# A change to a kernel

A Trainium2 kernel in raw Bass. Each change is traced through the code before it is run; then its result is given, and at the end why.

## The inputs

From the reference program:

~~~python
D_MODEL = 1024
BATCH = 1
SEQ = 256
DEPTH = 2
DEC_BATCH = 8
DEC_SEQ = 4
PAST_LEN = 2048
PAGE_SIZE = 128
MIX = D_MODEL
HEAD_DIM = 64
A_W = MIX // 4
B_W = (3 * MIX) // 8
C_W = MIX - A_W - B_W
A_DK = HEAD_DIM
A_DV = HEAD_DIM
A_HEADS = A_W // A_DV
B_BD = HEAD_DIM
B_BLOCKS = B_W // B_BD
C_DK = HEAD_DIM
C_DV = HEAD_DIM
C_HEADS = C_W // C_DV
LRU_C = 8.0
CONV_W = 4
CHUNK = 64
DN_CONV_CH = 2 * C_HEADS * C_DK + C_W
IN_SPLITS = (A_HEADS * A_DK, A_HEADS * A_DK, A_W, A_W, B_W, B_W,
             C_HEADS * C_DK, C_HEADS * C_DK, C_W, C_W, C_HEADS, C_HEADS)
N_IN = sum(IN_SPLITS)
PEER_HEADS = 8
PEER_DQ = 128
PEER_NKEYS = 128
PEER_TOPK = 16
PEER_N = PEER_NKEYS * PEER_NKEYS
PEER_BLOCK = 256
EPS = 1e-6
kernel_name = 'hymba_hgrn2_rglru_gdn_peer_step'
~~~

## The kernel

This version passes the check below. Parts that the changes do not touch are left out, as marked.

~~~python
from contextlib import ExitStack, contextmanager
import concourse.bass as bass
from concourse import mybir
F32 = mybir.dt.float32
BF16 = mybir.dt.bfloat16
F32R = mybir.dt.float32r
U32 = mybir.dt.uint32
ALU = mybir.AluOpType
ACT = mybir.ActivationFunctionType
AX = mybir.AxisListType.X
ds = bass.ds
P = 128
D = 1024
KD = D // P
DEPTH = 2
NP = 256
NB, NS = 8, 4
NT = NP + NB * NS
EPS = 1e-6
HD = 64
CONV = 4
A_PAIRS, B_TILES, C_PAIRS = 2, 3, 3
C_HEADS = 6
HEADS, NKEYS, TOPK = 8, 128, 16
RING = 3
PARTS = 3
IN_TILES = 26
SECTIONS = (3, 4, 2, 5, 0, 1)
# ... lines 29 to 32 left out
T_IN = 0
T_BETA = T_IN + IN_TILES
T_LOCAL0 = T_BETA + 1
T_GATE = T_LOCAL0 + LOCAL_T[0]
T_LOCAL1 = T_GATE + 1
T_HGRN = T_LOCAL1 + LOCAL_T[1]
T_OUT = T_HGRN + HGRN_T
T_QUERY = T_OUT + KD
# ... lines 41 to 46 stand in the diff
SIGM_Z = [2, 3]
GELU_Z = [11, 12, 13]
# ... lines 49 to 54 left out
SW = NP + NB * SS
SMALL = {}
_at = 0
# ... lines 58 to 64 stand in the diff
SMALL_W = _at
MIXC = {}
_at = 0
for _name, _n in (("block_ones", P), ("levels", 7 * P), ("tri", P), ("tri_s", 32), ("neg", P), ("neg_s", 32),
                  ("batch_cols", NB * 32), ("batch_rows", NB), ("block_rows", P // 8),
                  ("head_sum", 6 * 12), ("head_spread", 6 * P)):
# ... lines 71 to 77 stand in the diff
                  ("p_dc", 9 * 3), ("s_dc", 9 * NB * 3)):
    OUTS[_name] = (_at, _at + _n)
# ... lines 80 to 84 left out
    def __init__(self, eng, sem, base=0):
        self.eng, self.sem, self.base, self.n = eng, sem, base, 0
# ... lines 87 to 90 left out
class Steps:
    def __init__(self, eng, sem):
        self.eng, self.sem, self.n = eng, sem, 0
# ... lines 94 to 97 left out
    def wait(self, n):
        self.eng.wait_ge(self.sem, n)
# ... lines 100 to 102 left out
class Area:
    def __init__(self, tensor, at=0):
        self.tensor, self.at = tensor, at
    def take(self, *shape, dtype=None):
        n = 1
        for s in shape:
            n *= s
        ap = self.tensor[:, self.at:self.at + n]
        self.at += n
        assert self.at <= self.tensor.shape[1]
        if dtype is not None:
            ap = ap.bitcast(dtype)
        names = "abcd"[:len(shape)]
        if len(shape) > 1:
            ap = ap.rearrange(f"p ({' '.join(names)}) -> p {' '.join(names)}", **dict(zip(names, shape)))
        return ap
def spread(ap, axis, n):
    ap = ap.unsqueeze(axis)
    shape = list(ap.shape)
    shape[axis] = n
    return ap.broadcast_to(shape)
def batched(ap):
    return ap.rearrange("p k (b s) -> p k b s", b=NB)
@contextmanager
def signals(nc, names):
    with ExitStack() as ctx:
        sems = {n: ctx.enter_context(nc.semaphore(n)) for n in names.split()}
        yield sems
        for s in sems.values():
            nc.sync.sem_clear(s)
        nc.all_engine_barrier()
class Memory:
    def __init__(self, nc, ctx):
        def sb(name, shape, dtype=F32):
            return ctx.enter_context(nc.sbuf_tensor(name, shape, dtype))
# ... lines 138 to 140 left out
        self.keep = sb("keep", [P, KEEP_W])
        self.small = sb("small", [P, SMALL_W])
        self.mod = sb("mod", [P, 6 * KD, 1 + NB])
        self.gain = sb("gain", [P, 2, KD, 1 + NB])
# ... lines 145 to 158 stand in the diff
        self.mixc = a.take(MIXC_W)
        self.zact = a.take(14, NT)
        self.tok = a.take(3, 2 * C_HEADS)
# ... lines 162 to 168 left out
        self.after_local = a.at
        self.xb = a.take(B_TILES, XW)
# ... lines 171 to 178 stand in the diff
        self.best = t.take(2 * HEADS, TOPK)
        self.besti = t.take(2 * HEADS, TOPK, dtype=U32)
        self.bestf = t.take(2 * HEADS, TOPK)
        self.pos = t.take(HEADS * TOPK, dtype=U32)
# ... lines 183 to 188 stand in the diff
        return self.mixc[:, MIXC[name][0]:MIXC[name][1]]
    def out(self, name):
        return self.outs[:, OUTS[name][0]:OUTS[name][1]]
    def tile(self, n):
        return self.ring[:, n % RING, :].rearrange("p (k n) -> p k n", k=KD)
    def wait_tile(self, eng, n):
# ... lines 195 to 202 left out
def load_many(eng, m, stream, l, first, end):
    turns = (end - first) // RING
# ... lines 205 to 210 left out
def scale_shift(steps, m, which, ready):
# ... lines 212 to 214 left out
    at = product(0)
    for k in range(KD):
        hs = m.h[:, k, NP:NT].rearrange("p (b s) -> p b s", b=NB)
        steps.wait(at)
        gained = steps(v.tensor_tensor(hs, hs, spread(m.gain[:, which, k, 1:], 2, NS), ALU.mult))
        v.tensor_scalar(m.h[:, k, 0:NP], m.h[:, k, 0:NP], m.gain[:, which, k, 0:1], m.mod[:, shift + k, 0:1],
                        ALU.mult, ALU.add).then_inc(ready, 1)
        if k + 1 < KD:
            at = product(k + 1)
# ... lines 224 to 236 stand in the diff
    act.activation(m.square[:, k, :], m.x[:, k, :], ACT.Square).then_inc(ready, 1)
def sum_column(pe, m, k, out):
    return pe.matmul(out, m.ones, m.square[:, k, :], start=(k == 0), stop=(k == KD - 1))
def root_of_mean(act, m, sums):
    return act.activation(m.rms[:, :], sums, ACT.Sqrt, bias=m.eps, scale=1.0 / D)
# ... lines 242 to 250 left out
    eng.activation(m.parts[:, q % PARTS, 0, :], half_tile(m, t, half), ACT.Copy).then_inc(s["hi_ready"], 1)
def split_low(eng, m, s, first, g, j, half):
    t, q = first + j, 2 * j + half
    eng.wait_ge(s["hi_ready"], g * 2 * RING + (q + 1))
    eng.tensor_tensor(m.parts[:, q % PARTS, 1, :], half_tile(m, t, half), m.parts[:, q % PARTS, 0, :].bitcast(F32),
                      ALU.subtract).then_inc(m.done[t % RING] if half else s["lo_ready"], 1)
def wait_low(eng, m, s, first, g, j, half):
    t = first + j
    if half:
        eng.wait_ge(m.done[t % RING], g + (t // RING + 1))
    else:
# ... lines 262 to 274 stand in the diff
        for k in range(KD // 2):
            kk = half * KD // 2 + k
# ... lines 277 to 287 stand in the diff
def ada_product(pe, m, k, tile, ps):
    for j in range(4):
        mm = pe.matmul(ps[32 * j:32 * j + 32, 0:2 * P], m.cond[:, k, :], tile[:, 2 * P * j:2 * P * (j + 1)],
                       start=(k == 0), stop=(k == KD - 1))
# ... lines 292 to 294 left out
    for half in range(2):
        out = ps[:, 2 * P + 36 * half:2 * P + 36 * (half + 1)].rearrange("p (j c) -> p j c", j=4)
        mm = pe.matmul(out, rows[:, half * P:(half + 1) * P], corner, start=True, stop=True)
# ... lines 298 to 310 left out
def norm_gain(link, m, which, norm=None):
# ... lines 312 to 314 left out
def setup_block(nc, m, stream, x_in, c_in, keep_in):
    names = ("cond_loaded keep_loaded x_loaded cond_ready step squares_ready sums_ready root_ready rows_ready rows_out "
             "cols_ready cols_out")
    with signals(nc, names) as s, signals(nc, "ada_loaded0 ada_loaded1 ada_loaded2 ada_loaded3") as loaded, \
            nc.psum_tensor("ps_first", [P, 2, 512], F32) as ps, nc.psum_tensor("ps_sum", [P, 512], F32) as ps_sum, \
# ... lines 320 to 322 left out
        rows = Area(m.big, 2 * KD * D).take(2, 2 * P)
        first = KD * SECTIONS.index(0)
# ... lines 325 to 377 left out
def project_block(nc, m, l, hr, stream, small_in, mixc_in, state_in):
    names = ("small_loaded mixc_loaded states_loaded "
             "h_ready step z_out pads_ready hi_ready lo_ready parts_used h_hi h_lo")
    with signals(nc, names) as s, nc.psum_tensor("ps_z", [P, 4, 512], F32) as ps_z, \
            nc.psum_tensor("ps_tok", [P, 512], F32) as tok_ps, nc.Block() as block:
# ... lines 383 to 394 left out
            act.sem_inc(s["parts_used"], PARTS)
# ... lines 396 to 435 left out
        def _(v):
            steps = Steps(v, s["step"])
            def low(k):
                v.wait_ge(s["h_hi"], k + 1)
                v.tensor_tensor(hr[:, 1, k, :], m.h[:, k, :], hr[:, 0, k, :].bitcast(F32), ALU.subtract).then_inc(s["h_lo"], 1)
# ... lines 441 to 450 left out
        @block.tensor
        def _(pe):
# ... lines 453 to 459 stand in the diff
                for k in range(KD):
                    mm = pe.matmul(tok_ps[0:b - a, 12 * t:12 * t + 12], m.h[:, k, a:b], w[:, k, 0:12],
                                   start=(k == 0), stop=(k == KD - 1))
            mm.then_inc(m.done[T_BETA % RING], 1)
def local_block(nc, m, l, stream, ps_mod):
# ... lines 465 to 467 left out
    with signals(nc, names) as s, nc.psum_tensor("ps_q", [P, 6, 512], F32) as ps, nc.Block() as block:
# ... lines 469 to 487 left out
        rows = f.take(2 * P)
# ... lines 489 to 653 left out
def hgrn_block(nc, m, l, stream, ps_mod):
    C = 8
    BLOCKS = NP // C
# ... lines 657 to 661 left out
    with signals(nc, names) as s, nc.psum_tensor("ps_sums", [P, 3, 512], F32) as ps_sums, \
            nc.psum_tensor("ps_outer", [P, 4, 512], F32) as ps_outer, nc.Block() as block:
        f = Area(m.big, m.after_local)
        lb = f.take(A_PAIRS)
# ... lines 666 to 672 stand in the diff
        qt = f.take(A_PAIRS, NT)
# ... lines 674 to 681 left out
        after = f.take(A_PAIRS, BLOCKS, HD)
# ... lines 683 to 849 left out
            link(ve.tensor_scalar(lb, lb, m.par("lb_on"), None, ALU.mult))
# ... lines 851 to 919 left out
def delta_block(nc, m, l):
# ... lines 921 to 925 left out
    with signals(nc, names) as s, nc.psum_tensor("ps_1", [P, 1024], F32) as ps1, \
            nc.psum_tensor("ps_2", [P, 1024], F32) as ps2, nc.psum_tensor("ps_3", [P, 1024], F32) as ps3, \
            nc.psum_tensor("ps_4", [P, 1024], F32) as ps4, nc.Block() as block:
# ... lines 929 to 952 left out
        state = f.take(C_PAIRS, HD)
# ... lines 954 to 1208 left out
def output_block(nc, m, l, hr, stream, small_out, state_out):
# ... lines 1210 to 1213 left out
    HALF = KD // 2
    with signals(nc, names) as s, nc.psum_tensor("ps_w", [P, 8, 512], F32) as ps, nc.Block() as block:
        f = Area(m.big, m.free)
        sq = f.take(5, NT)
        tmp = f.take(KD, NB * NS)
# ... lines 1219 to 1228 left out
        def _(act):
# ... lines 1230 to 1232 left out
            act.activation(norm, ps[0:12, 4, 0:NT], ACT.Sqrt, bias=m.eps[0:12, :], scale=1.0 / HD).then_inc(s["root_ready"], 1)
            for k in range(KD):
                act.wait_ge(s["x_ready"], 2 * k + 2)
                square_column(act, m, k, s["squares2"])
            act.wait_ge(s["sums2"], 1)
# ... lines 1238 to 1244 stand in the diff
                    act.wait_ge(s["query_ready"], i + 1)
                else:
                    m.wait_done(act, T_QUERY + KD - 1)
                act.activation(m.query[:, h, :], ps[:, h, 0:NT], ACT.Copy).then_inc(s["query_out"], 1)
        @block.vector
        def _(v):
# ... lines 1251 to 1253 left out
            def gated(n):
                t = tiles[n]
                gate = m.zact[:, 6 + t, :] if t < 2 else m.zact[:, 11 + t - 5, :]
# ... lines 1257 to 1266 left out
            steps = Steps(v, s["step"])
# ... lines 1268 to 1273 left out
            v.wait_ge(s["x_ready"], 2 * KD)
            v.wait_ge(s["root2"], 1)
            inverse = steps(v.reciprocal(m.rms[:, :], m.rms[:, :]))
            steps.wait(inverse)
            for k in scale_shift(steps, m, 1, s["h_ready"]):
                pass
# ... lines 1280 to 1286 stand in the diff
            def half_product(half, first, end):
                for i in range(first, end):
# ... lines 1289 to 1328 left out
            for k in range(KD):
# ... lines 1330 to 1332 left out
                for i in range(HEADS):
                    h = (i + 1) % HEADS
                    mm = pe.matmul(ps[:, h, 0:NT], m.ring[:, t % RING, h * P:(h + 1) * P], m.h[:, k, :],
                                   start=(k == 0), stop=(k == KD - 1))
                    if k == KD - 1 and i < HEADS - 1:
# ... lines 1338 to 1348 stand in the diff
        def _(sp):
            load_many(sp, m, stream, l, T_U + RING, T_V + RING)
        @block.tensor
# ... lines 1352 to 1369 stand in the diff
            act.sem_inc(s["act_out"], RING)
# ... lines 1371 to 1381 stand in the diff
                gelu(g, j)
                split_high(act, m, s, T_U, g, j + 2, 1)
# ... lines 1384 to 1387 left out
            scores(1)
            tile(0, 0)
# ... lines 1390 to 1398 stand in the diff
        def _(pool):
# ... lines 1400 to 1421 stand in the diff
                link(v.tensor_tensor(c, spread(b[:, 0, :, :], 3, TOPK), spread(b[:, 1, :, :], 2, TOPK), ALU.add))
                score = m.sel[r, 2, tt, :].rearrange("p (h k) -> p h k", h=HEADS)
# ... lines 1424 to 1431 stand in the diff
                    link(v.tensor_copy(m.posf[r, :], m.posp[r, :]))
                    link(v.tensor_tensor(m.hit[r, :, :], spread(m.posf[r, :], 2, TOPK), spread(m.iota[r, 0:TOPK], 1, HEADS * TOPK),
                                         ALU.is_equal))
                    keys = m.bestf[r, side * HEADS:(side + 1) * HEADS, :]
# ... lines 1436 to 1461 stand in the diff
                act.activation(second[:, g, :, :], second[:, g, :, :], ACT.Square).then_inc(s["square_ready"], 1)
                act.wait_ge(s["square_ready"], q)
                act.activation(second[:, g, :, :], second[:, g, :, :], ACT.Relu, bias=m.ones[:, 0:1], scale=-1.0).then_inc(
# ... lines 1465 to 1469 left out
        def _(pe):
            pe.sem_inc(s["gate_ps"], SETS)
            for kind in range(3):
# ... lines 1473 to 1480 stand in the diff
                    pe.wait_ge(s["weighted"], i * SETS + (g + 1))
                    pe.wait_ge(s["second_ready"], i * SETS + (g + 1))
                    for c in range(GROUP):
                        if c % 2 == 0:
                            pe.wait_ge(s["first_ready"], i * (TURN // 2) + (g * GROUP // 2 + c // 2 + 1))
# ... lines 1486 to 1488 left out
        def _(pool):
            pool.wait_ge(s["turned_out"], 3)
            with pool.Fori(0, TURNS) as i:
                for g in range(SETS):
                    pool.wait_ge(s["gate_ps"], i * SETS + (g + 1))
                    pool.tensor_tensor(second[:, g, :, :], spread(m.iota, 1, GROUP),
                                       spread(selT[:, 1, ds(i * TURN + g * GROUP, GROUP)], 2, P),
                                       ALU.subtract).then_inc(s["distance_ready"], 1)
# ... lines 1497 to 1506 stand in the diff
                set_ = g % SETS
                v.wait_ge(s["gate_ps"], i * SETS + (g + 1))
# ... lines 1509 to 1517 left out
                v.tensor_tensor(a, a, ps_g[:, g, :, :].rearrange("p t e -> p e t"), ALU.mult).then_inc(s["weighted"], 1)
# ... lines 1519 to 1523 left out
            for g in range(SETS):
# ... lines 1525 to 1549 stand in the diff
                    hi, lo = part(m, 2 * j + half, 0), part(m, 2 * j + half, 1)
                    pe.wait_ge(s["hi_ready"], g * 2 * RING + (2 * j + half + 1))
                    for side in range(2):
# ... lines 1553 to 1571 stand in the diff
            act.sem_inc(s["parts_used"], PARTS)
            def tile(g, j):
                act.wait_ge(s["parts_used"], g * 2 * RING + (2 * j + PARTS - 2))
# ... lines 1575 to 1595 stand in the diff
            v.memset(zeros[:, :], 0.0).then_inc(s["zeroed"], 1)
# ... lines 1597 to 1607 stand in the diff
    with signals(nc, "y_ready saved") as s, nc.Block() as block:
# ... lines 1609 to 1614 left out
        def _(sp):
            for q in range(4):
                k = slice(2 * q, 2 * q + 2)
# ... lines 1618 to 1624 stand in the diff
        with nc.Fori(0, DEPTH) as l:
            with nc.sbuf_tensor("x_parts", [P, 2, KD, NT], F32R) as hr:
                project_block(nc, m, l, hr, stream, small_in, mixc_in, state_in)
            with nc.psum_tensor("ps_mod", [P, 512], F32) as ps_mod:
# ... lines 1629 to 1639 stand in the diff
        final_block(nc, m, y_out)
def host_layout(a):
# ... lines 1642 to 1646 left out
    stream = np.zeros((DEPTH, TILES, P, D), f)
    for n, section in enumerate(SECTIONS):
        rows = a["w_ada"].reshape(DEPTH, KD, P, 6, D)[:, :, :, section]
# ... lines 1650 to 1653 left out
    gate = stream[:, T_GATE].reshape(DEPTH, P, 8, P)
    for g, name in enumerate(("lru_wa", "lru_wx")):
        for t in range(B_TILES):
            for r in range(2):
                rows = slice(r * HD, (r + 1) * HD)
# ... lines 1659 to 1664 left out
    small = np.zeros((DEPTH, P, SMALL_W), f)
    def put(name, value):
        small[:, :, SMALL[name][0]:SMALL[name][1]] = value
# ... lines 1668 to 1672 left out
    first = np.concatenate([bias[0][:, :2 * KD], feat(a["norm1_g"])[0]], 1)
# ... lines 1674 to 1683 left out
    put("a_log", a["dn_A_log"][:, None, :])
    put("dt_bias", a["dn_dt_bias"][:, None, :])
# ... lines 1686 to 1691 stand in the diff
        put(name, a[key].reshape(DEPTH, NB, CONV - 1, n, P).transpose(0, 4, 3, 1, 2).reshape(DEPTH, P, -1))
    mixc = np.zeros((P, MIXC_W), f)
# ... lines 1694 to 1710 left out
    for n in range(6):
        for r in range(2):
# ... lines 1713 to 1725 stand in the diff
def host_outputs(r):
    import numpy as np
# ... lines 1728 to 1753 left out
~~~

## The check

Each version is built for the chip and then run in the instruction-level simulator with its race detector on. The run must end, and the outputs must be finite and agree with the reference within bounds. A version can fail by a data race, a semaphore race, a deadlock, NaN or inf, wrong values, a read of memory that it has not written, or a refusal by the build. The simulator fills memory that was never written with NaN and refuses most reads of bytes that still belong to an earlier tile.

## Change 1, to the kernel above

~~~diff
--- before.py
+++ after.py
@@ -41,6 +41,8 @@
 T_U = T_QUERY + KD
 T_V = T_U + NKEYS
 TILES = T_V + NKEYS
+TOPK_TILES = 90
+BIG = 36736
 OUT_K = (2, 3, 4, 0, 1, 5, 6, 7)
 SILU_Z = [0, 1, 6, 7, 23, 24, 25]
 PLAIN_Z = [4, 5, 8, 9, 10, 14, 15, 16, 17, 18, 19, 20, 21, 22]
@@ -58,7 +60,7 @@
 for _name, _n in (("norm1", KD), ("norm2", KD), ("b_ada", 6 * KD), ("lru_w", B_TILES * CONV), ("lru_b", B_TILES),
                   ("dn_w", 9 * CONV), ("ba", B_TILES), ("bx", B_TILES), ("lru_L", B_TILES), ("a_norm", 1),
                   ("dn_norm", 1), ("a_log", C_HEADS), ("dt_bias", C_HEADS), ("final", KD), ("lb", DEPTH * A_PAIRS),
-                  ("lb_on", 1), ("keys", NKEYS), ("lru_h", B_TILES * NB),
+                  ("lb_on", 1), ("keys", NKEYS), ("row_base", 2), ("lru_h", B_TILES * NB),
                   ("lru_conv", B_TILES * NB * (CONV - 1)), ("dn_conv", 9 * NB * (CONV - 1))):
     SMALL[_name] = (_at, _at + _n)
     _at += _n
@@ -71,7 +73,11 @@
     MIXC[_name] = (_at, _at + _n)
     _at += _n
 MIXC_W = _at
-KEEP_W = 3 * P + 1 + 3 * KD
+NSAMP = NB * NS
+FOLD = P // NSAMP
+SLOTS = HEADS * TOPK // FOLD
+KEEP_W = 3 * P + 1 + 3 * KD + NSAMP
+TOPK_GROUPS = ((0, P), (P, P), (NP, NSAMP))
 OUTS = {}
 _at = 0
 for _name, _n in (("p_h", B_TILES), ("s_h", B_TILES * NB), ("p_lc", B_TILES * 3), ("s_lc", B_TILES * NB * 3),
@@ -145,14 +151,15 @@
         self.cond = sb("cond", [P, KD, COND])
         self.rms = sb("rms", [P, NT])
         self.sel = sb("sel", [P, 3, 3, HEADS * TOPK])
-        self.big = sb("big", [P, NKEYS * NT])
-        self.act = self.big[:, :].rearrange("p (e t) -> p e t", t=NT)
+        self.big = sb("big", [P, BIG])
+        self.act = self.big[:, 0:NKEYS * NP].rearrange("p (e t) -> p e t", t=NP)
         self.ident = self.keep[:, 0:P]
         self.ones = self.keep[:, P:2 * P]
         self.iota = self.keep[:, 2 * P:3 * P]
         self.eps = self.keep[:, 3 * P:3 * P + 1]
         self.first_bias = self.keep[:, 3 * P + 1:3 * P + 1 + 2 * KD]
-        self.first_norm = self.keep[:, 3 * P + 1 + 2 * KD:KEEP_W]
+        self.first_norm = self.keep[:, 3 * P + 1 + 2 * KD:3 * P + 1 + 3 * KD]
+        self.folded = self.keep[:, 3 * P + 1 + 3 * KD:KEEP_W]
         self.loaded = [ctx.enter_context(nc.semaphore(f"tile_loaded{i}")) for i in range(RING)]
         self.done = [ctx.enter_context(nc.semaphore(f"tile_done{i}")) for i in range(RING)]
         a = Area(self.big)
@@ -171,8 +178,8 @@
         self.xc = a.take(9, XW)
         self.square = a.take(KD, NT)
         self.free = a.at
-        self.h = Area(self.big, NKEYS * NT - KD * NT).take(KD, NT)
-        t = Area(self.big, 80 * NT)
+        self.h = Area(self.big, BIG - KD * NT).take(KD, NT)
+        t = Area(self.big, TOPK_TILES * NP)
         self.query = t.take(HEADS, NT)
         self.score = t.take(3, 2 * HEADS, NKEYS)
         self.cand = t.take(HEADS, TOPK * TOPK)
@@ -183,6 +190,13 @@
         self.posp = t.take(HEADS * TOPK, dtype=U32)
         self.posf = t.take(HEADS * TOPK)
         self.hit = t.take(HEADS * TOPK, TOPK)
+        t = Area(self.big, NKEYS * NP)
+        self.rows = t.take(2, D)
+        self.tokens = t.take(D)
+        self.u_row = t.take(SLOTS, dtype=U32)
+        self.v_row = t.take(SLOTS, dtype=U32)
+        self.weight = t.take(SLOTS)
+        self.dot = t.take(SLOTS)
     def par(self, name):
         return self.small[:, SMALL[name][0]:SMALL[name][1]]
     def mix(self, name):
@@ -224,13 +238,15 @@
         steps.wait(gained)
         v.tensor_tensor(hs, hs, spread(m.mod[:, shift + k, 1:], 2, NS), ALU.add).then_inc(ready, 1)
         yield k
+def residual_prompt(v, m, which, k, psum, ready):
+    gate = (3 * which + 2) * KD + k
+    v.scalar_tensor_tensor(m.x[:, k, 0:NP], psum, m.mod[:, gate, 0:1], m.x[:, k, 0:NP], ALU.mult, ALU.add).then_inc(ready, 1)
 def residual(steps, m, which, k, psum, tmp, ready):
     v, gate = steps.eng, (3 * which + 2) * KD + k
     t = tmp[:, k, :].rearrange("p (b s) -> p b s", b=NB)
     gated = steps(v.tensor_tensor(t, psum[:, NP:NT].rearrange("p (b s) -> p b s", b=NB),
                                   spread(m.mod[:, gate, 1:], 2, NS), ALU.mult))
-    v.scalar_tensor_tensor(m.x[:, k, 0:NP], psum[:, 0:NP], m.mod[:, gate, 0:1], m.x[:, k, 0:NP],
-                           ALU.mult, ALU.add).then_inc(ready, 1)
+    residual_prompt(v, m, which, k, psum[:, 0:NP], ready)
     steps.wait(gated)
     v.tensor_tensor(m.x[:, k, NP:NT], m.x[:, k, NP:NT], tmp[:, k, :], ALU.add).then_inc(ready, 1)
 def square_column(act, m, k, ready):
@@ -262,13 +278,17 @@
         eng.wait_ge(s["lo_ready"], g * RING + (j + 1))
 def each_tile(eng, first, end, body):
     assert first % RING == 0
-    turns = end // RING
-    with eng.Fori(first // RING, turns) as g:
+    start, turns = first // RING, end // RING
+    if turns - start == 1:
         for j in range(RING):
-            body(g, j)
+            body(start, j)
+    elif turns > start:
+        with eng.Fori(start, turns) as g:
+            for j in range(RING):
+                body(g, j)
     for n in range(turns * RING, end):
         body(turns, n % RING)
-def split_product(pe, m, s, first, g, j, hr, out, columns=None):
+def split_product(pe, m, s, first, g, j, hr, out, tokens, columns=None):
     for half in range(2):
         hi, lo = part(m, 2 * j + half, 0), part(m, 2 * j + half, 1)
         pe.wait_ge(s["hi_ready"], g * 2 * RING + (2 * j + half + 1))
@@ -277,11 +297,11 @@
             if columns is not None:
                 pe.wait_ge(columns, kk + 1)
             for side in range(2):
-                pe.matmul(out, hi[:, k, :], hr[:, side, kk, :], start=(kk + side == 0), stop=False)
+                pe.matmul(out, hi[:, k, :], hr[:, side, kk, 0:tokens], start=(kk + side == 0), stop=False)
         wait_low(pe, m, s, first, g, j, half)
         for k in range(KD // 2):
             kk = half * KD // 2 + k
-            mm = pe.matmul(out, lo[:, k, :], hr[:, 0, kk, :], start=False, stop=(kk == KD - 1))
+            mm = pe.matmul(out, lo[:, k, :], hr[:, 0, kk, 0:tokens], start=False, stop=(kk == KD - 1))
         mm.then_inc(s["parts_used"], 1)
 def ada_index(i):
     return T_LOCAL0 + i if i < LOCAL_T[0] else T_LOCAL1 + i - LOCAL_T[0]
@@ -453,7 +473,7 @@
             for n in range(IN_TILES):
                 if n >= 4:
                     pe.wait_ge(s["z_out"], n - 3)
-                split_product(pe, m, s, T_IN, 0, n, hr, ps_z[:, n % 4, 0:NT], s["h_lo"] if n == 0 else None)
+                split_product(pe, m, s, T_IN, 0, n, hr, ps_z[:, n % 4, 0:NT], NT, s["h_lo"] if n == 0 else None)
             m.wait_tile(pe, T_BETA)
             w = m.tile(T_BETA)
             for t, (a, b) in enumerate(((0, 128), (128, 256), (256, 288))):
@@ -666,7 +686,7 @@
         omlb = f.take(A_PAIRS)
         gate = [None] + [f.take(A_PAIRS, NT) for _ in range(1, C)]
         key = f.take(A_PAIRS, NT)
-        q = f.take(A_PAIRS, NT)
+        q = m.zact[:, 9:11, :]
         start0 = f.take(A_PAIRS, NT)
         start1 = f.take(A_PAIRS, NT)
         since = f.take(A_PAIRS, NT)
@@ -1238,7 +1258,7 @@
             root_of_mean(act, m, ps[:, 0, 0:NT]).then_inc(s["root2"], 1)
             for k in range(KD):
                 act.wait_ge(s["h_ready"], 2 * k + 2)
-                act.activation(hr[:, 0, k, :], m.h[:, k, :], ACT.Copy).then_inc(s["h_hi"], 1)
+                act.activation(hr[:, 0, k, :], m.h[:, k, 0:NP], ACT.Copy).then_inc(s["h_hi"], 1)
             for i in range(HEADS):
                 h = (i + 1) % HEADS
                 if i < HEADS - 1:
@@ -1280,7 +1300,7 @@
             v.wait_ge(s["h_ready"], 2 * KD)
             for k in range(KD):
                 v.wait_ge(s["h_hi"], k + 1)
-                last = steps(v.tensor_tensor(hr[:, 1, k, :], m.h[:, k, :], hr[:, 0, k, :].bitcast(F32), ALU.subtract))
+                last = steps(v.tensor_tensor(hr[:, 1, k, :], m.h[:, k, 0:NP], hr[:, 0, k, :].bitcast(F32), ALU.subtract))
             steps.wait(last)
         @block.tensor
         def _(pe):
@@ -1338,11 +1358,8 @@
                         mm.then_inc(s["query_ready"], 1)
                 mm.then_inc(m.done[t % RING], 1)
 def experts_block(nc, m, l, hr, stream):
-    TT = 96
-    TURNS = NKEYS // RING
-    HALF = TURNS * 5 // 8
-    assert HALF * RING <= 80
-    names = "step score_ps score_out found act_out hi_ready lo_ready parts_used"
+    assert TOPK_TILES % RING == 0
+    names = "step score_ps score_out found act_out hi_ready lo_ready parts_used tokens_ps tokens_out folded"
     with signals(nc, names) as s, nc.psum_tensor("ps_s", [P, 2048], F32) as ps_s, \
             nc.psum_tensor("ps_u", [P, RING, 512], F32) as ps_u, nc.Block() as block:
         @block.sync
@@ -1352,18 +1369,24 @@
         def _(pe):
             def tile(g, j):
                 pe.wait_ge(s["act_out"], g * RING + (j + 1))
-                split_product(pe, m, s, T_U, g, j, hr, ps_u[:, j, 0:NT])
+                split_product(pe, m, s, T_U, g, j, hr, ps_u[:, j, 0:NP], NP)
             assert RING == 3
-            for tt in range(3):
+            for tt, (t0, n) in enumerate(TOPK_GROUPS):
                 if tt:
                     pe.wait_ge(s["score_out"], tt)
                 for h in range(HEADS):
                     for side in range(2):
                         r, c = side * 64, (side * HEADS + h) * NKEYS
-                        mm = pe.matmul(ps_s[0:TT, c:c + NKEYS], m.query[r:r + 64, h, tt * TT:(tt + 1) * TT],
+                        mm = pe.matmul(ps_s[0:n, c:c + NKEYS], m.query[r:r + 64, h, t0:t0 + n],
                                        m.par("keys")[r:r + 64, :], start=True, stop=True)
                 mm.then_inc(s["score_ps"], 1)
                 tile(0, tt)
+            pe.wait_ge(s["score_out"], 3)
+            for k in range(KD):
+                for q in range(FOLD):
+                    mm = pe.matmul(ps_s[q * NSAMP:(q + 1) * NSAMP, k * P:(k + 1) * P], m.h[:, k, NP:NT], m.ident,
+                                   start=True, stop=True)
+            mm.then_inc(s["tokens_ps"], 1)
             each_tile(pe, RING, NKEYS, tile)
         @block.scalar
         def _(act):
@@ -1371,11 +1394,12 @@
             act.sem_inc(s["parts_used"], PARTS)
             def scores(tt):
                 act.wait_ge(s["score_ps"], tt + 1)
-                act.activation(m.score[0:TT, tt, :, :].rearrange("p a b -> p (a b)"), ps_s[0:TT, :], ACT.Copy).then_inc(
+                n = TOPK_GROUPS[tt][1]
+                act.activation(m.score[0:n, tt, :, :].rearrange("p a b -> p (a b)"), ps_s[0:n, :], ACT.Copy).then_inc(
                     s["score_out"], 1)
             def gelu(g, j):
                 act.wait_ge(s["parts_used"], g * 2 * RING + (2 * (j + 1) + PARTS))
-                act.activation(m.act[:, ds(g * RING + j, 1), :].squeeze(1), ps_u[:, j, 0:NT],
+                act.activation(m.act[:, ds(g * RING + j, 1), :].squeeze(1), ps_u[:, j, 0:NP],
                                ACT.Gelu_apprx_tanh).then_inc(s["act_out"], 1)
             def tile(g, j):
                 split_high(act, m, s, T_U, g, j + 2, 0)
@@ -1390,9 +1414,11 @@
             scores(2)
             tile(0, 1)
             tile(0, 2)
-            each_tile(act, RING, HALF * RING, tile)
+            each_tile(act, RING, TOPK_TILES, tile)
             act.wait_ge(s["found"], 3)
-            each_tile(act, HALF * RING, NKEYS - 2, tile)
+            act.wait_ge(s["tokens_ps"], 1)
+            act.activation(m.tokens, ps_s[:, 0:D], ACT.Copy).then_inc(s["tokens_out"], 1)
+            each_tile(act, TOPK_TILES, NKEYS - 2, tile)
             for n in (NKEYS - 2, NKEYS - 1):
                 gelu(n // RING, n % RING)
         @block.gpsimd
@@ -1400,22 +1426,24 @@
             def tile(g, j):
                 for half in range(2):
                     split_low(pool, m, s, T_U, g, j, half)
-            each_tile(pool, 0, NKEYS, tile)
+            def first_half(g, j):
+                split_low(pool, m, s, T_U, g, j, 0)
+            each_tile(pool, 0, TOPK_TILES, tile)
+            each_tile(pool, TOPK_TILES, NKEYS, first_half)
         @block.vector
         def _(v):
             link = Chain(v, s["step"])
-            sides = m.score[0:TT, :, :, :]
-            r = slice(0, TT)
             def top16(values, best, index):
                 link(v.max(best[:, 0:8], values))
                 v.max_index(index[:, 0:8], best[:, 0:8], values)
                 link(v.match_replace(values, best[:, 0:8], values, -3.4e38))
                 link(v.max(best[:, 8:16], values))
                 link(v.max_index(index[:, 8:16], best[:, 8:16], values))
-            for tt in range(3):
+            for tt, (_, rows) in enumerate(TOPK_GROUPS):
+                r = slice(0, rows)
                 v.wait_ge(s["score_out"], tt + 1)
                 for n in range(2 * HEADS):
-                    top16(sides[:, tt, n, :], m.best[r, n, :], m.besti[r, n, :])
+                    top16(m.score[r, tt, n, :], m.best[r, n, :], m.besti[r, n, :])
                 link(v.tensor_copy(m.bestf[r, :, :], m.besti[r, :, :]))
                 b = m.best[r, :, :].rearrange("p (s h) k -> p s h k", s=2)
                 c = m.cand[r, :, :].rearrange("p h (a b) -> p h a b", a=TOPK)
@@ -1424,8 +1452,9 @@
                 pos = m.pos[r, :].rearrange("p (h k) -> p h k", h=HEADS)
                 for h in range(HEADS):
                     top16(m.cand[r, h, :], score[:, h, :], pos[:, h, :])
+                v.wait_ge(s["tokens_ps"], 1)
                 link(v.tensor_tensor(m.posf[r, :].rearrange("p (h k) -> p h k", h=HEADS), score,
-                                     score[:, :, 0:1].broadcast_to([TT, HEADS, TOPK]), ALU.subtract))
+                                     score[:, :, 0:1].broadcast_to([rows, HEADS, TOPK]), ALU.subtract))
                 link(v.tensor_copy(m.sel[r, 2, tt, :], m.posf[r, :]))
                 for side, op, arg in ((0, ALU.logical_shift_right, 4), (1, ALU.bitwise_and, 15)):
                     link(v.tensor_single_scalar(m.posp[r, :], m.pos[r, :], arg, op))
@@ -1436,26 +1465,44 @@
                     hit = m.hit[r, :, :].rearrange("p (h k) a -> p h k a", h=HEADS)
                     link(v.tensor_tensor(hit, hit, spread(keys, 2, TOPK), ALU.mult))
                     link(v.tensor_reduce(m.sel[r, side, tt, :], m.hit[r, :, :], AX, ALU.add))
-                v.sem_inc(s["found"], 1)
+                if tt < 2:
+                    v.sem_inc(s["found"], 1)
+            r = slice(0, NSAMP)
+            first, second = m.sel[r, 0, 2, :], m.sel[r, 1, 2, :]
+            base = m.par("row_base")
+            link(v.scalar_tensor_tensor(m.posf[r, :], first, float(NKEYS), second, ALU.mult, ALU.add))
+            link(v.tensor_scalar(m.posf[r, :], m.posf[r, :], base[r, 0:1], None, ALU.add))
+            for q in range(FOLD):
+                v.tensor_copy(m.u_row[q * NSAMP:(q + 1) * NSAMP, :], m.posf[r, q * SLOTS:(q + 1) * SLOTS]).then_inc(s["folded"], 1)
+            v.wait_ge(s["folded"], FOLD)
+            link(v.scalar_tensor_tensor(m.posf[r, :], second, float(NKEYS), first, ALU.mult, ALU.add))
+            link(v.tensor_scalar(m.posf[r, :], m.posf[r, :], base[r, 1:2], None, ALU.add))
+            for q in range(FOLD):
+                v.tensor_copy(m.v_row[q * NSAMP:(q + 1) * NSAMP, :], m.posf[r, q * SLOTS:(q + 1) * SLOTS]).then_inc(s["folded"], 1)
+            v.wait_ge(s["folded"], 2 * FOLD)
+            v.sem_inc(s["found"], 1)
+            def second_half(g, j):
+                v.wait_ge(s["lo_ready"], g * RING + (j + 1))
+                split_low(v, m, s, T_U, g, j, 1)
+            each_tile(v, TOPK_TILES, NKEYS, second_half)
 def gates_block(nc, m, l):
-    TT = 96
     GROUP = 4
-    TURN = 12
+    TURN = 16
     SETS = TURN // GROUP
-    TURNS = NT // TURN
-    names = "step exp_ready gates_ready turned turned_out first_ready distance_ready square_ready second_ready gate_ps weighted"
-    with signals(nc, names) as s, nc.sbuf_tensor("selT", [P, 3, NT], F32) as selT, \
-            nc.sbuf_tensor("onehot", [P, 2, SETS, GROUP, P], F32) as onehot, nc.psum_tensor("ps_t", [P, 2, 512], F32) as ps_t, \
+    TURNS = NP // TURN
+    names = "step folded exp_ready gates_ready turned turned_out first_ready distance_ready square_ready second_ready gate_ps weighted"
+    with signals(nc, names) as s, nc.sbuf_tensor("selT", [P, 3, NP], F32) as selT, \
+            nc.sbuf_tensor("onehot", [P, SETS, GROUP, P], F32) as second, nc.psum_tensor("ps_t", [P, 2, 512], F32) as ps_t, \
             nc.psum_tensor("ps_g", [P, SETS, GROUP, P], F32) as ps_g, nc.Block() as block:
-        e = m.sel[0:TT, 2, :, :].rearrange("p t (h k) -> p t h k", h=HEADS)
-        total = m.rms[0:TT, 0:3 * HEADS].rearrange("p (t h) -> p t h", h=HEADS)
-        first, second = onehot[:, 0, :, :, :], onehot[:, 1, :, :, :]
+        kinds = ((slice(0, P), slice(0, 2)), (slice(0, NSAMP), slice(2, 3)))
+        first = m.rows.rearrange("p a b -> p (a b)").rearrange("p (s g e) -> p s g e", s=SETS, g=GROUP)
         @block.scalar
         def _(act):
-            act.activation(m.sel[0:TT, 2, :, :], m.sel[0:TT, 2, :, :], ACT.Exp).then_inc(s["exp_ready"], 1)
+            for r, t in kinds:
+                act.activation(m.sel[r, 2, t, :], m.sel[r, 2, t, :], ACT.Exp).then_inc(s["exp_ready"], 1)
             for kind in range(3):
                 act.wait_ge(s["turned"], kind + 1)
-                act.activation(selT[:, kind, :], ps_t[:, kind % 2, 0:NT], ACT.Copy).then_inc(s["turned_out"], 1)
+                act.activation(selT[:, kind, :], ps_t[:, kind % 2, 0:NP], ACT.Copy).then_inc(s["turned_out"], 1)
             def group(i, g):
                 q = i * SETS + (g + 1)
                 act.wait_ge(s["distance_ready"], q)
@@ -1473,8 +1520,8 @@
                 if kind == 2:
                     pe.wait_ge(s["turned_out"], 1)
                     pe.wait_ge(s["gates_ready"], 1)
-                for tt in range(3):
-                    mm = pe.transpose(ps_t[:, kind % 2, tt * TT:(tt + 1) * TT], m.sel[0:TT, kind, tt, :], m.ident[0:TT, 0:TT])
+                for tt in range(2):
+                    mm = pe.transpose(ps_t[:, kind % 2, tt * P:(tt + 1) * P], m.sel[:, kind, tt, :], m.ident)
                 mm.then_inc(s["turned"], 1)
             with pe.Fori(0, TURNS) as i:
                 for g in range(SETS):
@@ -1497,10 +1544,18 @@
         @block.vector
         def _(v):
             link = Chain(v, s["step"])
-            v.wait_ge(s["exp_ready"], 1)
-            link(v.tensor_reduce(total, e, AX, ALU.add))
-            link(v.reciprocal(total, total))
-            v.tensor_tensor(e, e, spread(total, 3, TOPK), ALU.mult).then_inc(s["gates_ready"], 1)
+            for n, (r, t) in enumerate(kinds):
+                e = m.sel[r, 2, t, :].rearrange("p t (h k) -> p t h k", h=HEADS)
+                total = m.rms[r, 0:HEADS * (t.stop - t.start)].rearrange("p (t h) -> p t h", h=HEADS)
+                v.wait_ge(s["exp_ready"], n + 1)
+                link(v.tensor_reduce(total, e, AX, ALU.add))
+                link(v.reciprocal(total, total))
+                v.tensor_tensor(e, e, spread(total, 3, TOPK), ALU.mult).then_inc(s["gates_ready"], 1)
+            v.wait_ge(s["gates_ready"], 2)
+            for q in range(FOLD):
+                v.tensor_copy(m.weight[q * NSAMP:(q + 1) * NSAMP, :],
+                              m.sel[0:NSAMP, 2, 2, q * SLOTS:(q + 1) * SLOTS]).then_inc(s["folded"], 1)
+            v.wait_ge(s["folded"], FOLD)
             v.wait_ge(s["turned_out"], 3)
             v.sem_inc(s["weighted"], SETS)
             def onehots(i, g):
@@ -1525,25 +1580,32 @@
                 if g + 1 < SETS:
                     onehots(TURNS - 1, g + 1)
                 weigh(TURNS - 1, g)
-def combine_block(nc, m, l, stream):
+def combine_block(nc, m, l, stream, u_rows):
     AHEAD = 3
     assert RING % AHEAD == 0 and PARTS == 3
+    TURNS = NKEYS // RING
+    HALF = SLOTS // 2
+    DOT, ADD = 1, 2 + HALF
+    assert ADD + HALF <= TURNS - 3
     names = ("step zeroed summed hi_ready lo_ready parts_used act_hi act_lo x_ready squares_ready sums_ready root_loaded "
-             "root_ready")
-    with signals(nc, names) as s, nc.psum_tensor("ps_y", [P, 8, 512], F32) as ps, \
-            nc.sbuf_tensor("act_parts", [P, AHEAD, 2, NT], F32R) as act_parts, \
-            nc.sbuf_tensor("zeros", [P, NT], BF16) as zeros, \
-            nc.sbuf_tensor("gated", [P, KD, NB * NS], F32) as tmp, nc.Block() as block:
+             "root_ready fetched0 fetched1 row_used0 row_used1 dots_ready act_ready weighted samples_ready samples_summed")
+    with signals(nc, names) as s, nc.psum_tensor("ps_y", [P, KD, NP], F32) as ps, \
+            nc.psum_tensor("ps_n", [P, 512], F32) as ps_n, nc.psum_tensor("ps_m", [P, 512], F32) as ps_m, \
+            nc.sbuf_tensor("act_parts", [P, AHEAD, 2, NP], F32R) as act_parts, \
+            nc.sbuf_tensor("zeros", [P, 512], BF16) as zeros, \
+            nc.sbuf_tensor("gated", [P, KD, NSAMP], F32) as tmp, nc.Block() as block:
         def column(g, j):
             return m.act[:, ds(g * RING + j, 1), :].squeeze(1)
+        def pair(k):
+            return ps[:, 2 * k:2 * k + 2, :]
         @block.sync
         def _(sp):
             load_many(sp, m, stream, l, T_V + RING, TILES)
         @block.tensor
         def _(pe):
             pe.wait_ge(s["zeroed"], 1)
-            for k in range(KD):
-                pe.matmul(ps[:, k, 0:NT], zeros[:, 0:P], zeros[:, :], start=True, stop=False)
+            for k in range(KD // 2):
+                pe.matmul(pair(k), zeros[:, 0:P], zeros[:, :], start=True, stop=False)
             def tile(g, j):
                 pe.wait_ge(s["act_hi"], g * RING + (j + 1))
                 for half in range(2):
@@ -1553,19 +1615,25 @@
                         if side and half == 0:
                             pe.wait_ge(s["act_lo"], g * RING + (j + 1))
                         for k in range(KD // 2):
-                            pe.matmul(ps[:, half * KD // 2 + k, 0:NT], hi[:, k, :], act_parts[:, j % AHEAD, side, :],
+                            pe.matmul(ps[:, half * KD // 2 + k, :], hi[:, k, :], act_parts[:, j % AHEAD, side, :],
                                       start=False, stop=False)
                     wait_low(pe, m, s, T_V, g, j, half)
                     for k in range(KD // 2):
-                        mm = pe.matmul(ps[:, half * KD // 2 + k, 0:NT], lo[:, k, :], act_parts[:, j % AHEAD, 0, :],
+                        mm = pe.matmul(ps[:, half * KD // 2 + k, :], lo[:, k, :], act_parts[:, j % AHEAD, 0, :],
                                        start=False, stop=False)
                     mm.then_inc(s["parts_used"], 1)
-            each_tile(pe, 0, NKEYS, tile)
+            each_tile(pe, 0, RING * (TURNS - 2), tile)
+            pe.wait_ge(s["samples_ready"], 1)
             for k in range(KD):
-                pe.matmul(ps[:, k, 0:NT], zeros[:, 0:P], zeros[:, :], start=False, stop=True).then_inc(s["summed"], 1)
+                mm = pe.matmul(ps_m[:, NSAMP * k:NSAMP * (k + 1)], m.tokens[:, k * P:(k + 1) * P], m.folded,
+                               start=True, stop=True)
+            mm.then_inc(s["samples_summed"], 1)
+            each_tile(pe, RING * (TURNS - 2), NKEYS, tile)
+            for k in range(KD // 2):
+                pe.matmul(pair(k), zeros[:, 0:P], zeros[:, :], start=False, stop=True).then_inc(s["summed"], 1)
             for k in range(KD):
                 pe.wait_ge(s["squares_ready"], k + 1)
-                mm = sum_column(pe, m, k, ps[:, 0, 0:NT])
+                mm = sum_column(pe, m, k, ps_n[:, 0:NT])
             mm.then_inc(s["sums_ready"], 1)
         @block.scalar
         def _(act):
@@ -1575,21 +1643,36 @@
                 act.activation(act_parts[:, j % AHEAD, 0, :], column(g, j), ACT.Copy).then_inc(s["act_hi"], 1)
                 for half in range(2):
                     split_high(act, m, s, T_V, g, j, half)
-            each_tile(act, 0, NKEYS, tile)
+            each_tile(act, 0, RING * (DOT + HALF), tile)
+            act.wait_ge(s["dots_ready"], 1)
+            act.activation(m.dot, m.dot, ACT.Gelu_apprx_tanh).then_inc(s["act_ready"], 1)
+            each_tile(act, RING * (DOT + HALF), NKEYS, tile)
             act.activation(m.rms[:, 0:1], m.eps, ACT.Sqrt).then_inc(s["root_loaded"], 1)
             act.wait_ge(s["root_loaded"], 1)
             for k in range(KD):
-                act.wait_ge(s["x_ready"], 2 * k + 2)
+                act.wait_ge(s["x_ready"], k + 2)
                 square_column(act, m, k, s["squares_ready"])
             act.wait_ge(s["sums_ready"], 1)
-            root_of_mean(act, m, ps[:, 0, 0:NT]).then_inc(s["root_ready"], 1)
+            root_of_mean(act, m, ps_n[:, 0:NT]).then_inc(s["root_ready"], 1)
         @block.gpsimd
         def _(pool):
             def tile(g, j):
                 pool.wait_ge(s["act_hi"], g * RING + (j + 1))
                 pool.tensor_tensor(act_parts[:, j % AHEAD, 1, :], column(g, j), act_parts[:, j % AHEAD, 0, :].bitcast(F32),
                                    ALU.subtract).then_inc(s["act_lo"], 1)
-            each_tile(pool, 0, NKEYS, tile)
+            def fetch(table, index, slot):
+                pool.wait_ge(s[f"row_used{slot % 2}"], slot // 2 if table is u_rows else HALF + slot // 2)
+                pool.indirect_dma_start(m.rows[:, slot % 2, :], None, table,
+                                        bass.IndirectOffsetOnAxis(ap=index[:, slot % SLOTS:slot % SLOTS + 1], axis=0)).then_inc(
+                    s[f"fetched{slot % 2}"], 16)
+            v_rows = stream.rearrange("l t p d -> (l t p) d")
+            for turn in range(TURNS):
+                for table, index, at in ((u_rows, m.u_row, DOT - 1), (v_rows, m.v_row, ADD - 1)):
+                    if 0 <= turn - at < HALF:
+                        for q in range(2):
+                            fetch(table, index, 2 * (turn - at) + q)
+                each_tile(pool, RING * turn, RING * (turn + 1), tile)
+            each_tile(pool, RING * TURNS, NKEYS, tile)
         @block.vector
         def _(v):
             steps = Steps(v, s["step"])
@@ -1597,11 +1680,46 @@
             def tile(g, j):
                 for half in range(2):
                     split_low(v, m, s, T_V, g, j, half)
-            each_tile(v, 0, NKEYS, tile)
+            def tile_dot(g, j):
+                tile(g, j)
+                if j < 2:
+                    v.wait_ge(s[f"fetched{j}"], (g - (DOT - 1)) * 16)
+                    v.scalar_tensor_tensor(m.rows[:, j, :], m.rows[:, j, :], 1.0, m.tokens, ALU.mult, ALU.mult,
+                                           accum_out=m.dot[:, ds((g - DOT) * 2 + j, 1)]).then_inc(s[f"row_used{j}"], 1)
+            def tile_add(g, j):
+                tile(g, j)
+                if j < 2:
+                    v.wait_ge(s[f"fetched{j}"], (g - (ADD - HALF - 1)) * 16)
+                    if j:
+                        v.wait_ge(s["row_used0"], g - (ADD - HALF - 1))
+                    else:
+                        v.wait_ge(s["row_used1"], g - (ADD - HALF))
+                    v.scalar_tensor_tensor(m.tokens, m.rows[:, j, :], m.dot[:, ds((g - ADD) * 2 + j, 1)], m.tokens,
+                                           ALU.mult, ALU.add).then_inc(s[f"row_used{j}"], 1)
+            each_tile(v, 0, RING * DOT, tile)
+            each_tile(v, RING * DOT, RING * (DOT + HALF), tile_dot)
+            for q in range(2):
+                v.wait_ge(s[f"row_used{q}"], HALF)
+            v.sem_inc(s["dots_ready"], 1)
+            v.memset(m.tokens, 0.0).then_inc(s["weighted"], 1)
+            each_tile(v, RING * (DOT + HALF), RING * (DOT + HALF) + RING, tile)
+            v.wait_ge(s["act_ready"], 1)
+            v.tensor_tensor(m.dot, m.dot, m.weight, ALU.mult).then_inc(s["weighted"], 1)
+            v.wait_ge(s["weighted"], 2)
+            each_tile(v, RING * ADD, RING * (ADD + HALF), tile_add)
+            v.wait_ge(s["row_used1"], 2 * HALF)
+            v.sem_inc(s["samples_ready"], 1)
+            each_tile(v, RING * (ADD + HALF), RING * (TURNS - 1), tile)
+            v.wait_ge(s["samples_summed"], 1)
+            gate = 5 * KD
+            gated = steps(v.tensor_tensor(batched(tmp), batched(ps_m[:, 0:KD * NSAMP].rearrange("p (k t) -> p k t", k=KD)),
+                                          spread(m.mod[:, gate:gate + KD, 1:], 3, NS), ALU.mult))
+            steps.wait(gated)
+            v.tensor_tensor(m.x[:, :, NP:NT], m.x[:, :, NP:NT], tmp[:, :, :], ALU.add).then_inc(s["x_ready"], 1)
+            each_tile(v, RING * (TURNS - 1), NKEYS, tile)
             for k in range(KD):
-                v.wait_ge(s["summed"], k + 1)
-                residual(steps, m, 1, k, ps[:, k, :], tmp, s["x_ready"])
-            v.wait_ge(s["x_ready"], 2 * KD)
+                v.wait_ge(s["summed"], k // 2 + 1)
+                residual_prompt(v, m, 1, k, ps[:, k, :], s["x_ready"])
             v.wait_ge(s["root_ready"], 1)
             steps.wait(steps(v.reciprocal(m.rms[:, :], m.rms[:, :])))
 def final_block(nc, m, y_out):
@@ -1618,7 +1736,7 @@
                 sp.wait_ge(s["y_ready"], 2 * q + 2)
                 sp.dma_start(y_out[:, k, :], m.h[:, k, :]).then_inc(s["saved"], 16)
             sp.wait_ge(s["saved"], 64)
-def build(nc, stream, small_in, mixc_in, keep_in, state_in, x_in, c_in, y_out, small_out, state_out):
+def build(nc, stream, u_rows, small_in, mixc_in, keep_in, state_in, x_in, c_in, y_out, small_out, state_out):
     with ExitStack() as ctx:
         m = Memory(nc, ctx)
         setup_block(nc, m, stream, x_in, c_in, keep_in)
@@ -1629,11 +1747,11 @@
                 local_block(nc, m, l, stream, ps_mod)
                 hgrn_block(nc, m, l, stream, ps_mod)
             delta_block(nc, m, l)
-            with nc.sbuf_tensor("h_parts", [P, 2, KD, NT], F32R) as hr:
+            with nc.sbuf_tensor("h_parts", [P, 2, KD, NP], F32R) as hr:
                 output_block(nc, m, l, hr, stream, small_out, state_out)
                 experts_block(nc, m, l, hr, stream)
             gates_block(nc, m, l)
-            combine_block(nc, m, l, stream)
+            combine_block(nc, m, l, stream, u_rows)
             for sem in m.loaded + m.done:
                 nc.sync.sem_clear(sem)
             nc.all_engine_barrier()
@@ -1686,6 +1804,8 @@
     put("final", a["final_norm_g"].reshape(KD, P).T[None])
     put("lb", np.concatenate([a["lb_param"][n].reshape(A_PAIRS, P).T for n in range(DEPTH)], 1)[None])
     put("lb_on", (np.arange(DEPTH) > 0).astype(f)[:, None, None])
+    layer = np.arange(DEPTH)
+    put("row_base", np.stack([layer * NKEYS * NKEYS, (layer * TILES + T_V) * P], 1)[:, None, :])
     put("keys", np.concatenate([a["peer_k1"], a["peer_k2"]], 2).transpose(0, 2, 1))
     put("lru_h", a["state_lru_h"].reshape(DEPTH, NB, B_TILES, P).transpose(0, 3, 2, 1).reshape(DEPTH, P, -1))
     for name, key, n in (("lru_conv", "state_lru_conv", B_TILES), ("dn_conv", "state_dn_conv", 9)):
@@ -1713,13 +1833,14 @@
             heads_of[r * HD:(r + 1) * HD, n, 2 * n + r] = 1
     const("head_sum", heads_of.reshape(P, -1))
     const("head_spread", heads_of.transpose(2, 1, 0).reshape(12, -1))
-    keep = np.concatenate([np.eye(P), np.ones((P, P)), np.tile(np.arange(P), (P, 1)), np.full((P, 1), EPS), first], 1).astype(f)
+    keep = np.concatenate([np.eye(P), np.ones((P, P)), np.tile(np.arange(P), (P, 1)), np.full((P, 1), EPS), first,
+                           np.tile(np.eye(NSAMP), (FOLD, 1))], 1).astype(f)
     def heads(v, n):
         return v.reshape(DEPTH, NB, n, 2, HD, HD).transpose(0, 3, 4, 2, 1, 5).reshape(DEPTH, P, -1)
     state = np.concatenate([heads(a["state_hgrn"], A_PAIRS), heads(a["state_dn"], C_PAIRS)], 2)
     x = np.concatenate([a["x_prompt"].reshape(NP, D), a["x_sample"].reshape(NB * NS, D)], 0)
     c = np.concatenate([a["c_prompt"], a["c_sample"], np.zeros((COND - 1 - NB, D), f)], 0)
-    return {"stream": stream, "small": small, "mixc": mixc, "keep": keep, "state": np.ascontiguousarray(state),
+    return {"stream": stream, "u_rows": a["peer_u"].reshape(-1, D), "small": small, "mixc": mixc, "keep": keep, "state": np.ascontiguousarray(state),
             "x": np.ascontiguousarray(x.reshape(NT, KD, P).transpose(2, 1, 0)),
             "c": np.ascontiguousarray(c.reshape(COND, KD, P).transpose(2, 1, 0))}
 OUTPUTS = {"y": (P, KD, NT), "small_out": (DEPTH, P, OUTS_W), "state_out": (DEPTH, P, STATE_W)}
~~~

### Trace

**Step 1. The hunks in order.**
- Constants: TOPK_TILES=90, BIG=36736; `row_base` joins `small`; NSAMP=32, FOLD=4, SLOTS=128/4=32; `keep` grows by 32 columns.
- Memory: `act` becomes [P,128,256]; `h` sits at BIG-2304; the top-k area starts at 90*256; `rows`, `tokens`, `u_row`, `v_row`, `weight` and `dot` start at 32768.
- `residual_prompt` is split out; `each_tile` handles one or zero turns without a Fori; `split_product` takes `tokens`.
- hgrn: `q` becomes `m.zact[:, 9:11, :]`.
- output block: `hr` holds 256 tokens.
- experts: score groups of 128/128/32, a replicated transpose into `ps_s`, row indices, low halves shared by gpsimd and vector; new semaphores `tokens_ps`, `tokens_out`, `folded`.
- gates: TURN 16, 4 sets, `first` placed in `m.rows`, `weight` folded.
- combine: ps [P,8,256], `ps_n`, `ps_m`, indirect fetches by gpsimd, dots and adds by vector; semaphores `fetched*`, `row_used*` and others.
- build and host: `u_rows`, `row_base`, the folded identity.

**Step 2. Addresses in `big`.** Top-k: query 23040..25344, score to 31488, cand to 33536, best to 33792, besti to 34048, bestf to 34304, pos to 34432, posp to 34560, posf to 34688, hit to 36736. That ends exactly at BIG. `h` is 34432..36736, so posp, posf and hit overlay it. Does vector overwrite `h` while TensorE still reads it? The first posf write follows `v.wait_ge(s["tokens_ps"], 1)`, and that increment is on the last matmul reading `m.h`. The added wait closes this.

**Step 3. `tokens` and the indices.** `rows` is 32768..34816, tokens to 35840, u_row to 35872, v_row to 35904, weight to 35936, dot to 35968. ScalarE writes `tokens` over hit after `found` reaches 3, which vector raises once all index copies have completed through `folded`. u_row also lies in hit, whose last reader went through `link`. The `act` tiles from 90 on start at 23040 and come after `found` as well.

**Step 4. Can the `tokens_ps` wait block experts?** Vector stops at tt=0 until TensorE passes `score_out` 3 and tile(0,2). ScalarE issues scores 0..2 and tiles (0,0)..(0,2) without `found`; gpsimd supplies the lows for tiles below 90. Nothing in that path needs vector, so it moves.

**Step 5. Replicated transpose.** Outputs are 32 partitions at starts 0, 32, 64 and 96, with 128 columns inside banks 0 and 1. Each is a single start/stop product, so clearing bits around it does no harm. `ps_s` was read by scores(2) before `score_out` 3.

**Step 6. Shared `done` semaphores.** After tile 90 vector raises `done` for the second half, while gpsimd raised it before. `v.wait_ge(s["lo_ready"], g * RING + (j + 1))` makes vector follow gpsimd's first half of that tile, behind gpsimd's earlier tiles on a FIFO queue.

**Step 7. hgrn `q`.** Whether zact slots 9 and 10 are dead by then is decided by left-out lines.

**Step 8. gates.** `first` needs 4*4*128=2048 words, exactly `rows`. ps_g takes 4 banks and ps_t 2. The transposes of kind 2 read only groups 0 and 1, covered by `gates_ready` 1.

**Step 9. combine's constants.** HALF=16, DOT=1, ADD=18, TURNS=42; 34 <= 39 holds. PSUM: ps 4 banks, ps_n 1, ps_m 1. Row numbers stay far below 2^24, so the fp32 index arithmetic is exact. The V index, second*128+first plus `(layer * TILES + T_V) * P`, agrees with the flattened stream.

**Step 10. gpsimd in combine, first trips.** Turn 0: slots 0 and 1 wait for `row_used` >= 0, are fetched, then tiles 0..2 raise `act_lo` to 3. Turn 1: `0 <= turn - 0 < 16` holds, so `fetch` runs before `each_tile(pool, RING * turn, ...)`. Slot 2 waits for `row_used0` >= 1 and slot 3 for `row_used1` >= 3//2 = 1. Only then can gpsimd produce `act_lo` 4 for tile 3.

**Step 11. Who raises `row_used1` first?** Vector runs tiles 0..2 plainly, then `tile_dot` with g=1. At j=0 it splits tile 3, waits for `fetched0` >= 16 and raises `row_used0` to 1; slot 2 can go. At j=1 it calls `tile(1,1)` first, and the dot comes after. The second half of that tile waits for `hi_ready` >= 1*6+(3+1) = 10. No initial `sem_inc` on `row_used` appears, and the later wait for exactly HALF agrees with a start at zero.

**Step 12. Can `hi_ready` reach 10?** Half number 9 has q=3, so it goes into parts slot 0, which last held half 6 (tile 3, half 0). The body of `split_high` is partly left out. The ring is visible, though: PARTS credits, one `parts_used` per half, and the tile wait `g*6 + (2*j + PARTS - 2)`, which is number of the half plus 1. By that pattern half 9 needs `parts_used` 10, which is seven halves finished, half 6 included. Overwriting slot 0 sooner would destroy data TensorE still reads.

**Step 13. Can TensorE finish half 6?** Its `tile(1,0)` with half=0 runs side 0, then for side 1 `pe.wait_ge(s["act_lo"], g * RING + (j + 1))` = 4. gpsimd raises that only after the fetch of slot 3. The circle is: gpsimd on `row_used1` >= 1, vector on `hi_ready` >= 10, ScalarE on `parts_used` >= 10, TensorE on `act_lo` >= 4, gpsimd again. Halves 7 and 8 fit in slots 1 and 2 freed by halves 4 and 5, so the ring falls short by exactly one half.

**Step 14. Does some slack break the circle?** The two row buffers are already taken by slots 0 and 1. Vector cannot compute dot 1 before its split, since its program order is fixed. A gpsimd wait blocks its later instructions. No timing changes this, so every schedule arrives there in layer 0.

**Step 15. Remaining places.** The v fetch at turn 17 waits for 16 uses, and `tile_add` at g=18 waits for `fetched` >= (18-1)*16 = 272, seventeen fetches, which agrees. The `pair(k)` output is [P,2,256] against 512 moving columns: one bank, contiguous. The builder's opinion of the shape is not visible.

**Step 16. Weighing.** The four-engine circle at turn 1 of combine is certain given a ring wait in `split_high`. A build refusal over the 3-D output, or a live zact slot, is only possible. The forecast is a hang.

Verdict before the run: it deadlocks (chance of passing: 9 in 100).

### Result

The version failed with a data race.

~~~text
RaceCondition: Single-core race (core 0)
WRITE(rms) without proper synchronization with prior op READ(rms) which is DVE instruction #974, but this WRITE is only synchronized with DVE instructions through #973.
Prior Instruction I-6333 : DVE TensorTensor wait:S[step]>=2 out=[dt.float32@sel_set+768:[[1152, 128], [1, 256]]] in=[dt.float32@sel_set+768:[[1152, 128], [1, 256]], dt.float32@rms_set:[[288, 128], [1, 16], [0, 16]]] op=AluOpType.mult  update:S[gates_ready]++1
Current Instruction I-6335 : DVE TensorReduce wait:S[exp_ready]>=2 out=[dt.float32@rms_set:[[288, 32], [1, 8]]] in=[dt.float32@sel_set+1024:[[1152, 32], [16, 8], [1, 16]]] op=AluOpType.add axis=AxisListType.X  update:S[step]++1
~~~

## Trying a fix

In `gates_block` the change turned one softmax over 96 rows into a loop over `kinds`, both totals starting at `m.rms` column 0. DVE #974 is the prompt groups' multiply, reading 16 totals. The sample `TensorReduce` then writes 8 of them on partitions 0 to 31; its wait `exp_ready` >= 2 covers ScalarE only, and DVE is ordered just through #973. The repair needs a wait or separate columns; `HEADS * t.start` gives 0..16 and 16..24, as the old three-group layout did, with no new wait. No other printed total is reused so. This run stopped before `combine_block`, where the circle of steps 10 to 14 stands: gpsimd's slot 3 fetch precedes `act_lo` 4. Running a turn's tiles before its fetches breaks it.

~~~diff
--- before.py
+++ after.py
@@ -1547,5 +1547,5 @@
             for n, (r, t) in enumerate(kinds):
                 e = m.sel[r, 2, t, :].rearrange("p t (h k) -> p t h k", h=HEADS)
-                total = m.rms[r, 0:HEADS * (t.stop - t.start)].rearrange("p (t h) -> p t h", h=HEADS)
+                total = m.rms[r, HEADS * t.start:HEADS * t.stop].rearrange("p (t h) -> p t h", h=HEADS)
                 v.wait_ge(s["exp_ready"], n + 1)
                 link(v.tensor_reduce(total, e, AX, ALU.add))
@@ -1668,9 +1668,9 @@
             v_rows = stream.rearrange("l t p d -> (l t p) d")
             for turn in range(TURNS):
+                each_tile(pool, RING * turn, RING * (turn + 1), tile)
                 for table, index, at in ((u_rows, m.u_row, DOT - 1), (v_rows, m.v_row, ADD - 1)):
                     if 0 <= turn - at < HALF:
                         for q in range(2):
                             fetch(table, index, 2 * (turn - at) + q)
-                each_tile(pool, RING * turn, RING * (turn + 1), tile)
             each_tile(pool, RING * TURNS, NKEYS, tile)
         @block.vector
~~~

The totals no longer share words, and 24 columns fit in `rms`. In combine, turn t's fetches now wait only for dots or adds of turn t, whose tiles gpsimd has already served; vector needs the rows at turn t+1. Every count stays the same, at turns 16 to 18 too. The risk is a fault that neither run has reached in combine: an indirect fetch, the paired PSUM output, or sample values. Passing is more likely than not. Chance of passing: 66 in 100.

The patched version failed with a semaphore race.

~~~text
SemaphoreRace: Pool (I-8025) drains, which waits for semaphore $107 fetched0 to reach 1024, the software DGE's count for the DMAs it queued on it, but the semaphore is at 512 after being decremented or cleared without a dma_reset: on hardware Pool is still waiting (dma_reset the semaphore before clearing it).
~~~

### A second try, on top of the first

The run shows the totals' race and the circle gone: the first layer passed combine, and a fault they hid now shows. Each of `fetched0` and `fetched1` takes 2 * HALF = 32 indirect DMAs a layer, hence 32 * 16 = 512. `signals` clears them on leaving the block, but the software DGE keeps its count, so the second layer queues up to 1024 while the semaphore stands at 512, and Pool's drain I-8025 never ends. Change 1 set this off with gpsimd's first printed DMAs inside `signals`. The message offers dma_reset; the printed code shows no form of it. Keeping both semaphores in `Memory`, uncleared over the layers, makes both counts agree. The two vector waits must then add l * 512, written 2 * HALF * 16; the other users count only within `row_used`.

~~~diff
--- before.py
+++ after.py
@@ -163,4 +163,5 @@
         self.loaded = [ctx.enter_context(nc.semaphore(f"tile_loaded{i}")) for i in range(RING)]
         self.done = [ctx.enter_context(nc.semaphore(f"tile_done{i}")) for i in range(RING)]
+        self.fetched = [ctx.enter_context(nc.semaphore(f"row_fetched{i}")) for i in range(2)]
         a = Area(self.big)
         self.mixc = a.take(MIXC_W)
@@ -1589,5 +1590,5 @@
     assert ADD + HALF <= TURNS - 3
     names = ("step zeroed summed hi_ready lo_ready parts_used act_hi act_lo x_ready squares_ready sums_ready root_loaded "
-             "root_ready fetched0 fetched1 row_used0 row_used1 dots_ready act_ready weighted samples_ready samples_summed")
+             "root_ready row_used0 row_used1 dots_ready act_ready weighted samples_ready samples_summed")
     with signals(nc, names) as s, nc.psum_tensor("ps_y", [P, KD, NP], F32) as ps, \
             nc.psum_tensor("ps_n", [P, 512], F32) as ps_n, nc.psum_tensor("ps_m", [P, 512], F32) as ps_m, \
@@ -1665,5 +1666,5 @@
                 pool.indirect_dma_start(m.rows[:, slot % 2, :], None, table,
                                         bass.IndirectOffsetOnAxis(ap=index[:, slot % SLOTS:slot % SLOTS + 1], axis=0)).then_inc(
-                    s[f"fetched{slot % 2}"], 16)
+                    m.fetched[slot % 2], 16)
             v_rows = stream.rearrange("l t p d -> (l t p) d")
             for turn in range(TURNS):
@@ -1684,5 +1685,5 @@
                 tile(g, j)
                 if j < 2:
-                    v.wait_ge(s[f"fetched{j}"], (g - (DOT - 1)) * 16)
+                    v.wait_ge(m.fetched[j], (g - (DOT - 1)) * 16 + l * (2 * HALF * 16))
                     v.scalar_tensor_tensor(m.rows[:, j, :], m.rows[:, j, :], 1.0, m.tokens, ALU.mult, ALU.mult,
                                            accum_out=m.dot[:, ds((g - DOT) * 2 + j, 1)]).then_inc(s[f"row_used{j}"], 1)
@@ -1690,5 +1691,5 @@
                 tile(g, j)
                 if j < 2:
-                    v.wait_ge(s[f"fetched{j}"], (g - (ADD - HALF - 1)) * 16)
+                    v.wait_ge(m.fetched[j], (g - (ADD - HALF - 1)) * 16 + l * (2 * HALF * 16))
                     if j:
                         v.wait_ge(s["row_used0"], g - (ADD - HALF - 1))
~~~

Semaphore and software count both reach 512 after the first layer and 1024 after the second, so the drain is satisfied, and the vector waits in the second layer start at 528. New risks: `l` in a vector wait is a form not printed elsewhere, the two semaphores end the kernel at 1024 instead of zero, and wrong sample values would show only now. A pass is more likely than not. Chance of passing: 70 in 100.

The patched version passed the check.

The run confirms that the three patches together pass in the simulator; none ran on a chip. The race and the drain are cured. The fetch reorder was never tested alone, and its circle rests on a guess at left-out `split_high` lines, which try 1 states as standing and try 2 calls gone. Its "wait only for dots or adds of turn t" fails at turn 17, where `row_used` >= 16 means turn 16's dots. Given up: the fetches' place ahead of a turn's tiles, and semaphores that end at zero; a repeated launch was not tried.

## Why change 1 failed

The rule that decides the race: a Vector instruction that writes, without reading them, words that an earlier Vector instruction reads has to be ordered after that read, even on one queue. It comes from the race message. The multiply in the loop over `kinds` is not wrapped in a `Chain` link, and the one wait between it and the next trip's reduce, `exp_ready` >= 2, covers ScalarE only. Before the change one reduce, one reciprocal and one multiply covered all three groups, so nothing in that block wrote `total` after the multiply.

The second fault has its own rule, from the second message: the software DGE's count of the DMAs queued on a semaphore outlives a clear of that semaphore. A semaphore that gpsimd's DMAs raise again after a clear must have been reset with its count, or else be left uncleared. The kernel before the change was protected because its printed DMAs are issued from `sp`.

Chip harm of the first race is unclear. The Trainium skill's Vector engine page says an instruction that is not held may start early, and gives stale reads after writes as measured; the fault here is a write after a read, and no run here was on a chip.

The trace in hindsight. Step 8 stopped short. It counted `first`, the PSUM banks and "The transposes of kind 2 read only groups 0 and 1, covered by `gates_ready` 1", but never walked the vector loop over `kinds`. Writing out the `rms` slice of both trips, with `v.wait_ge(s["gates_ready"], 2)` only after the loop, shows the collision.

Step 14's "every schedule arrives there in layer 0" is false for this run: `gates_block` comes before `combine_block`, and the check stopped there. The circle of steps 10 to 13 follows from printed waits plus an inferred ring wait in `split_high`. It is likely real, but no run had the old fetch order with the race mended, and the patched version avoids it. Step 16 therefore forecast a fault in a later block.

Step 11 checked that the `row_used` counts start at zero, and step 15 checked `fetched` within one layer. Neither carried the DMA counts through the clear in `signals` into the second layer, where the first patched version failed.

To carry over. When one computation becomes a loop over groups that shares a scratch tensor, write out each trip's slice and, where the slices overlap, find a wait that covers the last reader of one trip, or an explicit drain, before the first writer of the next, even on the same Vector queue. When gpsimd starts to issue DMAs on a semaphore, follow its count across every clear as well.
